# A change to a kernel

A Trainium2 kernel in raw Bass for eight cores. Each change is traced through the code before it is run; then its result is given, and at the end why.

## The inputs

From the reference program:

~~~python
D_MODEL = 1024
BATCH = 1
SEQ = 1024
DEPTH = 1
CHUNK = 64
Q_BLOCK = 128
HEAD_DIM = 64
N_SB_HEADS = 8
N_FOX_HEADS = 8
SB_WIDTH = N_SB_HEADS * HEAD_DIM
FOX_WIDTH = N_FOX_HEADS * HEAD_DIM
N_BRANCHES = 2
D_FF = 2816
CONV_WIDTH = 3
EPS = 1e-6
OFF_SB = 0
OFF_FOX = OFF_SB + 3 * SB_WIDTH
OFF_FORGET = OFF_FOX + 3 * FOX_WIDTH
OFF_GATE = OFF_FORGET + N_FOX_HEADS
IN_COLS = OFF_GATE + N_BRANCHES * D_MODEL
kernel_name = "hybrid_stickbreak_fox_convffn"
_drawn_inputs = setup_inputs
def setup_inputs(seed: int = 0) -> dict:
    key = jax.random.key(seed)
    ks = jax.random.split(key, 16)
    nrm = lambda k, shape, fan_in: jax.random.normal(k, shape, jnp.float32) * fan_in ** -0.5
    gain = lambda k, shape: 1.0 + 0.1 * jax.random.normal(k, shape, jnp.float32)
    return {
        "x": jax.random.normal(ks[0], (BATCH, SEQ, D_MODEL), jnp.float32),
        "g_mix": gain(ks[1], (DEPTH, D_MODEL)),
        "w_in": nrm(ks[2], (DEPTH, D_MODEL, IN_COLS), D_MODEL),
        "b_forget": jax.random.uniform(ks[3], (DEPTH, N_FOX_HEADS), jnp.float32, 1.0, 5.0),
        "b_gate": 0.01 * jax.random.normal(ks[4], (DEPTH, N_BRANCHES * D_MODEL), jnp.float32),
        "g_q": gain(ks[5], (DEPTH, HEAD_DIM)),
        "g_k": gain(ks[6], (DEPTH, HEAD_DIM)),
        "w_o_sb": nrm(ks[7], (DEPTH, SB_WIDTH, D_MODEL), SB_WIDTH),
        "w_o_fox": nrm(ks[8], (DEPTH, FOX_WIDTH, D_MODEL), FOX_WIDTH),
        "w_out": nrm(ks[9], (DEPTH, D_MODEL, D_MODEL), D_MODEL),
        "g_ffn": gain(ks[10], (DEPTH, D_MODEL)),
        "w_up": nrm(ks[11], (DEPTH, D_MODEL, 2 * D_FF), D_MODEL),
        "conv_w": nrm(ks[12], (DEPTH, CONV_WIDTH, 2 * D_FF), CONV_WIDTH),
        "conv_b": 0.01 * jax.random.normal(ks[13], (DEPTH, 2 * D_FF), jnp.float32),
        "w_down": nrm(ks[14], (DEPTH, D_FF, D_MODEL), D_FF),
    }
def setup_inputs(seed=0):
    import zlib
    import numpy as np
    out = dict(_drawn_inputs(seed))
    spreads = {}
    factors = {'b_gate': 25.936, 'g_q': 3.476, 'g_k': 3.37, 'conv_b': 8.0}
    for name, (base, spread) in spreads.items():
        noise = np.random.default_rng([zlib.crc32(name.encode()), seed]).standard_normal(out[name].shape)
        drawn = base * np.exp(spread * noise) if base else spread * noise
        out[name] = __import__('jax').numpy.asarray(drawn.astype(out[name].dtype))
    for name, factor in factors.items():
        out[name] = (out[name] * factor).astype(out[name].dtype)
    return out
~~~

## The kernel

This version passes the check below. Parts that the changes do not touch are left out, as marked.

~~~python
from contextlib import ExitStack
import concourse.bass as bass
from concourse import mybir
F32 = mybir.dt.float32
F32R = mybir.dt.float32r
ALU = mybir.AluOpType
ACT = mybir.ActivationFunctionType
NCORES = 8
P = 128
S = 1024
D = 1024
H = 8
# ... lines 13 to 16 left out
KT = D // P
TB = S // P
HALF = 512
# ... lines 20 to 23 left out
PAIRS = H // 2
W = 1024
RAWS, LATE_RAWS, RING = 6, 2, 3
WARM = 20
SB, FX = 0, 1
UNITS = 2 * (H + 1)
SB_HALO, FX_HALO = H, 2 * H + 1
# ... lines 31 to 38 left out
ORDER = [("v", SB, i) for i in range(4)]
# ... lines 40 to 54 left out
WIDX = {key: w for w, key in enumerate(ORDER)}
# ... lines 56 to 58 left out
ITEMS = []
for _i in range(4):
    ITEMS += [("x", 2 * _i), ("w", _i), ("x", 2 * _i + 1)]
ITEMS += [("w", w) for w in range(4, NW)]
ITEM_OF_W = {n: i for i, (kind, n) in enumerate(ITEMS) if kind == "w"}
ITEM_OF_X = {n: i for i, (kind, n) in enumerate(ITEMS) if kind == "x"}
def whole(w):
    return ORDER[w][0] in ("q", "gate", "branch", "out", "up")
SPLIT = [w for w in range(NW) if not whole(w)]
FIRST_DOWN = SPLIT.index(WIDX["down", 0])
def slot_of(w):
# ... lines 70 to 74 left out
        return ("ring", (FIRST_DOWN + late - RING - 2) % RING) if late < RING else ("x", late - RING)
    if RING <= n < RING + 2:
        return ("keys", n - RING)
# ... lines 78 to 90 stand in the diff
    if kind == "w" and whole(n):
        return None
    if kind == "x" or n < 4 or n >= WIDX["branch", 0] or ORDER[n] in (("k", 0), ("v", FX, 3)):
        return "vector"
    return "pool"
HIGH_COUNT = [sum(splitter(j) is not None for j in range(i + 1)) for i in range(len(ITEMS))]
LOW_COUNT = [sum(splitter(j) == splitter(i) for j in range(i + 1)) for i in range(len(ITEMS))]
def unit_index(a):
    return a if a < SB_HALO else a - 1
def build(nc, xt, wall, cols_in, mats_in, hmask_in, pad_in, out):
    cum_dram = nc.dram_tensor("neg_cum_forget", (H, S), F32, kind="Internal").ap()
    with ExitStack() as ctx:
# ... lines 103 to 106 left out
        def sem(name):
            return ctx.enter_context(nc.semaphore(name))
        raw = [sb(f"raw{j}", [P, W])[:] for j in range(RAWS)]
# ... lines 110 to 115 left out
        kk = sb("k_split", [P, 4, S], F32R)
# ... lines 117 to 126 left out
        stage_t = sb("stage", [P, KT * T])
        stage = [stage_t[:, HALF * c:HALF * c + HALF] for c in range(2)]
        o_t = sb("attn_out", [P, KT * T])
        o_full = o_t[:].rearrange("p (k t) -> p k t", k=KT)
        cum_t = sb("cum", [P, KT * T])
        cum = cum_t[:, 0:S]
# ... lines 133 to 137 left out
        halo_q = sb("halo_queries", [P, 2, HALO_AT + P], F32R)
# ... lines 139 to 150 left out
        gates_by = [t.rearrange("p (m b t) -> p m b t", m=n, b=2)[:, j] for t, n in (
            (prob_t[:, 3 * S - 6 * T:3 * S], 3), (qf_t[:], 2), (rms_t[:, 0:6 * T], 3)) for j in range(n)]
        gates = [gates_by[m // 2][:, m % 2, :] for m in range(2 * KT)]
        mix = cum_t[:].rearrange("p (k t) -> p k t", k=KT)
        h2 = rms_t[:].rearrange("p (k t) -> p k t", k=KT)
# ... lines 156 to 161 stand in the diff
        y_tmp = [stage_t[:, 2 * T * j:2 * T * (j + 1)].rearrange("p (b t) -> p b t", b=2) for j in range(4)]
        u_full = [stage_t[:, 4 * T + 2 * T * j:4 * T + 2 * T * (j + 1)].rearrange("p (c t) -> p c t", c=2) for j in range(2)]
        r2 = norm[:, 0:T]
# ... lines 165 to 168 left out
        pjb = [pj[:, 0:HALF], pj[:, HALF:]]
        tp, pv = tv[:, 0:HALF], tv[:, HALF:]
        turn_bank = [[t[:, 0:HALF], t[:, HALF:]] for t in sc]
        values_bank = [pv[:, 0:2 * P], pv[:, 2 * P:4 * P]]
        halo_ps = tp
        halo_low = [prob_t[:, 2 * S:2 * S + HALF], norm[:, 0:HALF]]
        halo_z = [cum_t[0:2 * H, 0:S], sc[FX_HALO % 2][0:2 * H, :]]
        v_bank = [pjb[0], pjb[1], sc[0][:, 0:HALF], sc[0][:, HALF:], sc[1][:, 0:HALF], sc[1][:, HALF:], tp, pjb[0]]
        q_bank = {SB: [sc[1][:, 0:HALF], sc[1][:, HALF:], tp, pjb[1]], FX: [pjb[0]] * PAIRS}
        trio = [t[:].rearrange("p (b n) -> p b n", b=2) for t in (pj, sc[0], sc[1])]
        out_bank = [trio[j][:, b, :] for j in (2, 0, 1) for b in range(2)]
        raw_in = [sem(f"raw_in{j}") for j in range(RAWS + LATE_RAWS)]
        w_high, low_v, low_g, w_used = sem("w_high"), sem("low_v"), sem("low_g"), sem("w_used")
        cols_sem, mats_sem, masks_sem, pad_sem = sem("cols_in"), sem("mats_in"), sem("masks_in"), sem("pad_in")
        ones_set, eps_set, gq_set = sem("ones_set"), sem("eps_set"), sem("gq_set")
        const_r, wf_high, wf_low = sem("const_r"), sem("wf_high"), sem("wf_low")
        squared, sq_added = sem("squared"), sem("sq_added")
        col_summed, row_summed, forget_done = sem("col_summed"), sem("row_summed"), sem("forget_done")
        col_ln, col_scale, row_ln, row_scale, own_scale = (sem(n) for n in ("col_ln", "col_scale", "row_ln", "row_scale", "own_sc"))
# ... lines 188 to 195 stand in the diff
        absd, expd, lned, summed, scanned, sb_w = (sem(n) for n in ("absd", "expd", "lned", "summed", "scanned", "sb_w"))
        fx_exp, inv_den, fx_w = sem("fx_exp"), sem("inv_den"), sem("fx_w")
        turned, pt_high, pt_low, pv_used = sem("turned"), sem("pt_high"), sem("pt_low"), sem("pv_used")
        half_out, o_sum, o_done = sem("half_out"), sem("o_sum"), sem("o_done")
        halo_q_set, halo_q_in, h_low, h_sum, h_masked = sem("halo_q_set"), sem("halo_q_in"), sem("h_low"), sem("h_sum"), sem("h_masked")
        hp_turned, hp_high, hp_low, hpv_done, hq_act, hq_dve, hq_picked, h_half, h_osum, h_odone = (sem(n) for n in (
            "hp_turned", "hp_high", "hp_low", "hpv_done", "hq_act", "hq_dve", "hq_picked", "h_half", "h_osum", "h_odone"))
        g_scaled, g_sig = sem("g_scaled"), sem("g_sig")
        y_mul, y_add = sem("y_mul"), sem("y_add")
        x_own_in, x2_done, x2_sq, ss_added, ss2, r2_ln, r2_done = (sem(n) for n in (
            "x_own_in", "x2_done", "x2_sq", "ss_added", "ss2", "r2_ln", "r2_done"))
        h2_done, u_normed = sem("h2_done"), sem("u_normed")
        u_tap2, u_tap1, u_conv, u_silu, a_full, a_high, a_low = (sem(n) for n in (
            "u_tap2", "u_tap1", "u_conv", "u_silu", "a_full", "a_high", "a_low"))
        half_done, out_copied, stored = sem("half_done"), [sem("out_copied0"), sem("out_copied1")], [sem("stored0"), sem("stored1")]
# ... lines 211 to 217 left out
        def low_done(i):
            return (low_g if splitter(i) == "pool" else low_v), LOW_COUNT[i]
        def split_ready(eng, w):
            eng.wait_ge(*low_done(ITEM_OF_W[w]))
        def prob(a):
            return prob_buf[2 if a == SB_HALO else a % 2]
# ... lines 224 to 230 left out
        def scores_of(a):
            return halo_z[(SB_HALO, FX_HALO).index(a)] if a in (SB_HALO, FX_HALO) else sc[a % 2][:]
        def halo_picked():
            return tp[:, 0:H * 33].rearrange("p (m e x) -> p m e x", e=2, x=33)[:, :, :, 0:32:8]
        def branch_of(a):
            return SB if a <= SB_HALO else FX
# ... lines 237 to 242 stand in the diff
        block = ctx.enter_context(nc.Block())
        @block.sync
        def _(sp):
            def load(i):
                j = RAW_PREV[i]
                if j is not None:
                    if splitter(j):
                        sp.wait_ge(*low_done(j))
                    else:
                        sp.wait_ge(w_used, ITEMS[j][1] + 1)
                    if ITEMS[j][0] == "x":
# ... lines 254 to 259 stand in the diff
            for i in range(3):
                load(i)
            sp.dma_start(mats[:], mats_in[:, 0:2, :]).then_inc(mats_sem, 16)
            sp.dma_start(stage_t[:, 0:2 * P].rearrange("p (a b) -> p a b", a=2), mats_in[:, 2:4, :]).then_inc(masks_sem, 16)
            sp.dma_start(hmask[:], hmask_in).then_inc(masks_sem, 16)
            sp.dma_start(o_t[0:H, 0:S], pad_in).then_inc(pad_sem, 16)
            for i in range(3, len(ITEMS)):
                if i == ITEM_OF_W[WIDX["k", 2]]:
                    sp.wait_ge(f_dve, 3)
                    sp.dma_start(cum_dram[:, :], cum[0:H, :]).then_inc(cum_stored, 16)
                if i == ITEM_OF_W[WIDX["out", 1]]:
                    sp.wait_ge(hq_picked, 2)
                    sp.dma_start(x_own, xt[:, :, OWN0:S].rearrange("k p t -> p k t")).then_inc(x_own_in, 16)
                load(i)
            sp.wait_ge(out_copied[1], 1)
            sp.dma_start(out[:, HALF:D], out_t[:, HALF:D]).then_inc(stored[1], 16)
            sp.wait_ge(stored[1], 16)
        @block.gpsimd
        def _(pool):
# ... lines 279 to 284 left out
            def halo_queries(p):
                pool.wait_ge(q_low, 3 if p >= PAIRS else 2 if p == PAIRS - 1 else 1)
                if p:
                    pool.wait_ge(halo_scored, p)
                else:
                    pool.wait_ge(halo_q_set, 1)
                for e in range(2):
                    at = halo_q[:, e, HALO_AT:HALO_AT + 64].rearrange("p (s k n) -> p s k n", s=2, n=8)[:, :, 0:HALO, 0]
                    o = pool.tensor_copy(at, qhl[:, p % PAIRS, e, :, 0:HALO].bitcast(F32))
                o.then_inc(halo_q_in, 1)
# ... lines 295 to 304 stand in the diff
        def _(pe):
            def plain(o, w, kts, moving, ready=None, first=0, last=KT - 1):
                i = ITEM_OF_W[w]
                pe.wait_ge(raw_in[RAW[i]], 16 * RAW_FILLS[i])
                for kt in kts:
                    if ready:
                        ready(kt)
                    mm = pe.matmul(o[:, 0:T], raw[RAW[i]][:, kt * P:(kt + 1) * P], moving[:, kt, :], start=kt == first, stop=kt == last)
# ... lines 313 to 318 left out
            def v_sb(t, kts):
                for kt in kts:
                    hi, lo = (a[:, HALF * (kt % 2):HALF * (kt % 2) + HALF] for a in parts(kt // 2))
                    mm = v_step(v_bank[t], t, kt, hi, lo, kt == 0, kt == KT - 1)
                    if t == TB - 1 and kt % 2 == 1:
                        mm.then_inc(w_used, 1)
# ... lines 325 to 331 left out
            def queries(br, p):
                w = WIDX["q", br, p]
                pe.wait_ge(own_scaled, KT)
                plain(q_bank[br][p], w, range(KT), x_scaled).then_inc(w_used, 1)
            def keys(p, c, kts):
                w = WIDX["k", p]
                split_ready(pe, w)
                hi, lo = (t.rearrange("p (k n) -> p k n", k=KT) for t in parts(w))
                for kt in kts:
                    xh, xl = (xhl[:, kt, s, HALF * c:HALF * c + HALF] for s in range(2))
                    pe.matmul(pjb[c], hi[:, kt, :], xh, start=kt == 0, stop=False)
                    pe.matmul(pjb[c], hi[:, kt, :], xl, start=False, stop=False)
                    mm = pe.matmul(pjb[c], lo[:, kt, :], xh, start=False, stop=kt == KT - 1)
                if kts[-1] == KT - 1:
                    mm.then_inc((k_half, w_used)[c], 1)
            def keys_norm(p, c):
                pe.wait_ge(k_sq, 2 * (p - PAIRS) + c + 1)
                if p == PAIRS:
                    pe.wait_ge(pt_high, 2 * H - 2)
                    pe.wait_ge(pt_low, 2 * H - 2)
                pe.matmul(norm_bank(p)[c], head_ones, norm[:, 0:HALF], start=True, stop=True).then_inc(k_norm, 1)
            def queries_norm():
                pe.wait_ge(q_sq, 1)
                pe.wait_ge(o_sum, 6)
                pe.wait_ge(h_sum, 1)
                pe.matmul(tp[:, 0:2 * T], head_ones, norm[:, 0:2 * T], start=True, stop=True)
# ... lines 358 to 365 stand in the diff
                if a >= 2:
                    pe.wait_ge(score_free, a - 1)
                    pe.wait_ge(pt_high, 2 * u - 2)
                    pe.wait_ge(pt_low, 2 * u - 2)
# ... lines 370 to 375 stand in the diff
                pe.matmul(o[:, S - P:S], identr[:], maskr[:, br, :], start=False, stop=True).then_inc(scored, 1)
            def score_halo(p):
                pe.wait_ge(halo_q_in, p + 1)
                if p == PAIRS:
                    pe.wait_ge(h_osum, 2)
                for a in heads_of(p):
                    h = unit_index(a) % H
                    for c in range(2):
                        at = HALO_AT - 64 * c - h
                        mm = pe.matmul(halo_ps, halo_q[:, h % 2, at:at + P], kk[:, k_slot(a), HALF * c:HALF * c + HALF],
                                       start=h == 0 and c == 0, stop=h == H - 1 and c == 1)
                mm.then_inc(halo_scored, 1)
# ... lines 388 to 391 left out
            def weights_ready(a):
                if branch_of(a) == SB:
                    pe.wait_ge(sb_w, a + 1)
                else:
                    pe.wait_ge(fx_w, a - SB_HALO)
# ... lines 397 to 402 left out
            def values(a):
# ... lines 404 to 408 left out
                for f in range(2):
                    pe.wait_ge(pt_high, 2 * u + f + 1)
                    pe.wait_ge(pt_low, 2 * u + f + 1)
# ... lines 412 to 436 left out
            def v_fx(n, kts=range(KT)):
# ... lines 438 to 441 left out
                elif n < 4:
                    pe.wait_ge(pt_high, 2 * H)
                    pe.wait_ge(pt_low, 2 * H)
# ... lines 445 to 448 left out
                for kt in kts:
# ... lines 450 to 453 left out
                    if t == TB - 1 and kt % 4 == 3:
                        mm.then_inc(w_used, 1)
                if t < TB - 1 and kts[-1] == KT - 1:
                    mm.then_inc(v_done, 1)
            def gate(m):
                w = WIDX["gate", m]
                if m < 9 and m % 3 != 1:
                    pe.wait_ge(k_ln, 2 * (m // 3 + 1) + 1 + GATE_BANK[m])
                else:
                    pe.wait_ge(g_scaled, max(n for n in range(m) if GATE_BANK[n] == GATE_BANK[m]) + 1)
                plain(pjb[GATE_BANK[m]], w, range(KT), x_scaled).then_inc(w_used, 1)
# ... lines 465 to 468 left out
            for part in range(3):
                if part == 1:
                    pe.wait_ge(*low_done(ITEM_OF_X[0]))
# ... lines 472 to 475 left out
            for kt in range(1, KT):
                pe.wait_ge(*low_done(ITEM_OF_X[kt]))
# ... lines 478 to 502 left out
            for p in range(PAIRS):
# ... lines 504 to 506 left out
                else:
                    pe.wait_ge(q_scaled, Q_AT[FX, p - 1] + 1)
                keys(p, 0, range(KT))
                if p == 0:
                    pe.wait_ge(f_summed, 2)
# ... lines 512 to 515 left out
                keys(p, 1, range(6))
                if p:
                    turn(a)
                keys(p, 1, range(6, KT))
                pe.wait_ge(k_staged, 2 * p + 1)
                queries(FX, p)
# ... lines 522 to 524 left out
                if p == 0:
                    pe.wait_ge(k_staged, 2)
                    queries(SB, PAIRS - 1)
# ... lines 528 to 535 stand in the diff
            pe.wait_ge(k_staged, 2 * PAIRS)
            keys(PAIRS, 1, range(6))
            turn(a)
            keys(PAIRS, 1, range(6, KT))
# ... lines 540 to 559 left out
            for p in range(PAIRS + 1, 2 * PAIRS):
# ... lines 561 to 566 left out
                keys(p, 0, range(KT))
                turn(a)
                if p == PAIRS + 1:
                    pe.wait_ge(v_low, 3 * TB)
                else:
# ... lines 572 to 584 stand in the diff
            gate(9)
            gate(10)
            turn(a)
            gate(11)
            values(a)
            turn(b)
            gate(12)
            values(b)
            gate(13)
            gate(14)
            halo_weigh(FX)
            gate(15)
            halo_values(FX)
            def branch(m, br):
                w = WIDX["branch", m]
                if m == 0:
                    pe.wait_ge(g_scaled, 2 * KT)
                elif m < 3:
                    pe.wait_ge(score_free, UNITS)
                    pe.wait_ge(pt_high, 4 * H)
                    pe.wait_ge(pt_low, 4 * H)
# ... lines 606 to 614 left out
            for m in range(KT):
                if m >= 3:
                    branch(m, SB)
                branch(m, FX).then_inc(w_used, 1)
# ... lines 619 to 629 left out
            for m in range(3):
                output(m, range(KT - 1, KT)).then_inc(w_used, 1)
            for m in range(3, KT):
                output(m, range(KT)).then_inc(w_used, 1)
# ... lines 634 to 637 left out
            def up(f, kts=range(KT)):
                for c in range(2):
# ... lines 640 to 649 left out
                    if kts[-1] == KT - 1:
                        mm.then_inc(w_used, 1)
            def down(f):
# ... lines 653 to 657 left out
                for c in range(2):
                    half = slice(HALF * c, HALF * c + HALF)
# ... lines 660 to 663 left out
                mm.then_inc(w_used, 1)
# ... lines 665 to 678 left out
        def _(act):
            high_at = [0]
            def square(i):
                w = ITEMS[i][1]
                act.activation(x_scaled[:, w, :], raw[RAW[i]][:, OWN0:S], ACT.Copy, scale=cols[:, CG_MIX + w:CG_MIX + w + 1]).then_inc(own_scaled, 1)
                if w >= 2:
                    act.wait_ge(sq_added, max(w - 2, 1))
                act.activation(prob_buf[w % 2], raw[RAW[i]], ACT.Square).then_inc(squared, 1)
            def high_to(n):
                for i in range(high_at[0], n):
# ... lines 689 to 692 left out
                    act.wait_ge(raw_in[RAW[i]], 16 * RAW_FILLS[i])
                    kind, w = ITEMS[i]
                    t = raw[RAW[i]]
                    if kind == "x":
                        act.activation(xhl[:, w, 0, :], t, ACT.Copy, scale=cols[:, CG_MIX + w:CG_MIX + w + 1]).then_inc(w_high, 1)
                    else:
                        if PREV[w] is not None:
                            act.wait_ge(w_used, PREV[w] + 1)
                        elif slot_of(w)[0] == "x":
                            act.wait_ge(w_used, WIDX["branch", 0])
                        act.activation(parts(w)[0], t, ACT.Copy).then_inc(w_high, 1)
# ... lines 704 to 708 left out
            def v_out(br, n):
                hh, t = divmod(n, TB)
                if br == SB:
                    if t < TB - 1:
                        act.wait_ge(v_done, t + 1)
                    else:
                        act.wait_ge(w_used, 4)
# ... lines 716 to 720 left out
                else:
                    act.wait_ge(w_used, WIDX["v", FX, 2 * hh] + 2)
# ... lines 723 to 725 left out
            def q_out(group):
# ... lines 727 to 732 left out
                for e, src in enumerate((slice(0, HD), slice(HD, P))):
                    for dst in (slice(0, HD), slice(HD, P)):
                        a = act.activation(qhl[dst, first:end, e, 0, :], qf[src, first:end, :], ACT.Copy)
                a.then_inc(q_high, 1)
            def k_out(p, c):
                if p < PAIRS:
                    act.wait_ge(k_staged, 2 * p + c + 1)
                else:
                    act.wait_ge(k_normed, 2 * (p - PAIRS) + c + 1)
                if p >= 2:
# ... lines 743 to 750 stand in the diff
                act.wait_ge(q_normed, 1)
                if n:
                    act.wait_ge(k_normed, n)
                act.activation(norm[:, 0:HALF], stage[c], ACT.Square).then_inc(k_sq, 1)
            def k_inverse(p, c):
                n = 2 * (p - PAIRS) + c
                act.wait_ge(k_norm, n + 1)
                act.activation(norm[:, 0:HALF], norm_bank(p)[c], ACT.Ln, scale=1.0 / HD, bias=eps).then_inc(k_ln, 1)
                act.wait_ge(k_ln, n + 1)
                act.activation(norm[:, 0:HALF], norm[:, 0:HALF], ACT.Exp, scale=-0.5).then_inc(k_inv, 1)
            def sb_exp(a):
                rows = slice(0, 2 * H if a == SB_HALO else P)
                if a == SB_HALO:
# ... lines 764 to 771 left out
            def sb_ln(a):
                rows = slice(0, 2 * H if a == SB_HALO else P)
                act.wait_ge(expd, a + 1)
                act.activation(prob(a)[rows, :], prob(a)[rows, :], ACT.Ln, bias=1.0).then_inc(lned, 1)
            def sb_end(a):
                rows = slice(0, 2 * H if a == SB_HALO else P)
                act.wait_ge(score_free, a + 1)
                act.activation(prob(a)[rows, :], prob(a)[rows, :], ACT.Exp).then_inc(sb_w, 1)
# ... lines 780 to 789 stand in the diff
                x = a - SB_HALO - 1
                rows = slice(0, 2 * H if a == FX_HALO else P)
# ... lines 792 to 799 stand in the diff
                    act.wait_ge(turned, k + 1)
                    if k >= 2:
                        act.wait_ge(pv_used, k - 1)
                    act.activation(pt[:, f, :, 0, :], turn_bank[a % 2][f].rearrange("p (k t) -> p k t", k=4), ACT.Copy).then_inc(pt_high, 1)
            def half_sum(a):
                u = unit_index(a)
                own, other = rows_of(a)
# ... lines 807 to 809 left out
                act.activation(otmp[own, :], values_bank[u % 2][other, :], ACT.Copy).then_inc(half_out, 1)
# ... lines 811 to 817 left out
            def halo_weights(br):
# ... lines 819 to 822 left out
                act.activation(pth[:, :, 0, :], tph, ACT.Copy).then_inc(hp_high, 1)
            def halo_copy(br):
                act.wait_ge(hpv_done, 2 * br + 1)
                act.activation(prob((SB_HALO, FX_HALO)[br])[0:4 * H, 0:HALF], tp[0:4 * H, :], ACT.Copy).then_inc(hq_act, 1)
            def halo_out(br):
# ... lines 828 to 832 left out
                act.activation(otmp_h[HD:P, :, :], pvh[0:HD, :, 1, :], ACT.Copy).then_inc(h_half, 1)
# ... lines 834 to 837 left out
            act.activation(wf[:, :, 0:4, :], wf_full, ACT.Copy).then_inc(wf_high, 1)
            high_to(13)
            act.wait_ge(col_summed, 1)
            act.activation(rcol, pv[:, 0:TB], ACT.Ln, scale=1.0 / D, bias=eps).then_inc(col_ln, 1)
# ... lines 842 to 848 left out
            act.activation(rms, sc[0][:], ACT.Ln, scale=1.0 / D, bias=eps).then_inc(row_ln, 1)
# ... lines 850 to 852 left out
            for c in range(2):
                act.wait_ge(forget_done, c + 1)
                act.activation(prob_buf[2][0:H, HALF * c:HALF * c + HALF], (pv, pjb[1])[c][4 * H:5 * H, :], ACT.Copy).then_inc(f_crossed, 1)
            act.wait_ge(f_scaled, 2)
            act.activation(prob_buf[2][0:H, :], prob_buf[2][0:H, :], ACT.Identity, bias=cols[0:H, C_BF:C_BF + 1]).then_inc(f_act, 1)
            act.wait_ge(f_act, 1)
            act.activation(cum[0:H, :], prob_buf[2][0:H, :], ACT.Abs).then_inc(f_act, 1)
            act.wait_ge(f_act, 2)
            act.activation(cum[0:H, :], cum[0:H, :], ACT.Exp, scale=-1.0).then_inc(f_act, 1)
            q_out(0)
            act.wait_ge(f_act, 3)
            act.activation(cum[0:H, :], cum[0:H, :], ACT.Ln, bias=1.0).then_inc(f_act, 1)
# ... lines 865 to 898 left out
            sb_ln(SB_HALO)
            sb_end(b)
            act.wait_ge(q_norm, 1)
            act.activation(norm[:, 0:2 * T], tp[:, 0:2 * T], ACT.Ln, scale=1.0 / HD, bias=eps)
            act.activation(norm[:, 2 * T:4 * T], pv[:, 0:2 * T], ACT.Ln, scale=1.0 / HD, bias=eps).then_inc(q_ln, 1)
# ... lines 904 to 906 left out
            turn_out(b)
            high_through("v", FX, 2)
            sb_end(SB_HALO)
            half_sum(b)
            k_square(PAIRS, 0)
            halo_weights(SB)
# ... lines 913 to 918 stand in the diff
            k_inverse(PAIRS, 1)
            k_out(PAIRS, 1)
            for n in range(2 * TB):
                if n == 2:
                    halo_out(SB)
                if n in (10, 13):
                    fx_weights(heads_of(PAIRS)[n // 13])
                v_out(FX, n)
                if n in (5, 8):
                    high_through(*(("v", FX, 3), ("k", PAIRS + 1))[n // 8])
            for p in range(PAIRS + 1, 2 * PAIRS):
                a, b = heads_of(p - 1)
                if p > PAIRS + 1:
                    fx_weights(a)
                if p > PAIRS + 1:
                    fx_weights(b)
                k_square(p, 0)
                turn_out(a)
                k_inverse(p, 0)
                k_out(p, 0)
                half_sum(a)
                k_square(p, 1)
                turn_out(b)
                k_inverse(p, 1)
                half_sum(b)
                k_out(p, 1)
                if p + 1 < 2 * PAIRS:
                    high_through("k", p + 1)
# ... lines 947 to 955 stand in the diff
            act.preload_act_table_set("sigmoid_and_others")
            half_sum(b)
            def sigmoid(m):
                n = CB_GATE + KT * (m % 2) + m // 2
                act.wait_ge(g_scaled, m + 1)
                act.activation(gates[m], gates[m], ACT.Sigmoid, bias=cols[:, n:n + 1]).then_inc(g_sig, 1)
            halo_weights(FX)
            for m in range(6):
                sigmoid(m)
            halo_copy(FX)
            for m in range(6, 12):
                sigmoid(m)
            halo_out(FX)
# ... lines 969 to 971 left out
            def channels_out(m):
                act.wait_ge(x2_done, m + 1)
                act.activation(h2[:, m, :], x2[:, m, :], ACT.Copy, scale=cols[:, CG_FFN + m:CG_FFN + m + 1]).then_inc(h2_done, 1)
# ... lines 975 to 980 left out
            act.activation(r2, out_bank[0][:, 0:T], ACT.Ln, scale=1.0 / D, bias=eps).then_inc(r2_ln, 1)
            act.wait_ge(r2_ln, 1)
            act.activation(r2, r2, ACT.Exp, scale=-0.5).then_inc(r2_done, 1)
            def conv_start(f):
# ... lines 985 to 987 left out
                for c in range(2):
                    n = c * FT + f
                    act.activation(u_conv_t[f % 2][:, c, :], u_full[f % 2][:, c, HALO:T], ACT.Identity,
                                   scale=cols[:, C_TAP[2] + n:C_TAP[2] + n + 1], bias=cols[:, C_CONV_B + n:C_CONV_B + n + 1]).then_inc(u_tap2, 1)
# ... lines 992 to 994 left out
            def act_out(f):
                act.wait_ge(a_full, f + 1)
                act.activation(act_t[:, f, 0, :], act_full[f % 2], ACT.Copy).then_inc(a_high, 1)
# ... lines 998 to 1012 left out
            act.activation(out_t[:, 0:HALF], tv[:, 0:HALF], ACT.Copy).then_inc(out_copied[0], 1)
            act.wait_ge(out_copied[0], 1)
            act.dma_start(out[:, 0:HALF], out_t[:, 0:HALF]).then_inc(stored[0], 16)
            act.wait_ge(stored[0], 16)
        @block.vector
        def _(dve):
            low_at = [0]
            def low_to(n):
                for i in range(low_at[0], n):
# ... lines 1022 to 1026 left out
                    if kind == "x":
                        dve.scalar_tensor_tensor(out=xhl[:, w, 1, :], in0=t, scalar=cols[:, CG_MIX + w:CG_MIX + w + 1],
                                                 in1=xhl[:, w, 0, :].bitcast(F32), op0=ALU.mult, op1=ALU.subtract).then_inc(low_v, 1)
                    else:
                        hi, lo = parts(w)
                        dve.tensor_tensor(lo, t, hi.bitcast(F32), ALU.subtract).then_inc(low_v, 1)
# ... lines 1033 to 1035 left out
            def v_out(br, n):
# ... lines 1037 to 1039 left out
                dve.wait_ge(v_high, n + 1 + (TB if br == FX else 0))
                dve.scalar_tensor_tensor(out=v[:, t, h, 1, :], in0=src.rearrange("p (h d) -> p h d", d=HD), scalar=rcol[:, t:t + 1],
                                         in1=v[:, t, h, 0, :].bitcast(F32), op0=ALU.mult, op1=ALU.subtract).then_inc(v_low, 1)
            def q_full(br, p):
                dve.wait_ge(w_used, WIDX["q", br, p] + 1)
# ... lines 1045 to 1048 left out
            def q_out(group):
                _, first, end = Q_GROUPS[group]
                dve.wait_ge(q_high, group + 1)
                for e, src in enumerate((slice(0, HD), slice(HD, P))):
                    for dst in (slice(0, HD), slice(HD, P)):
                        d = dve.tensor_tensor(qhl[dst, first:end, e, 1, :], qf[src, first:end, :], qhl[src, first:end, e, 0, :].bitcast(F32),
                                              ALU.subtract)
                d.then_inc(q_low, 1)
            def k_full(p, c):
                if c:
                    dve.wait_ge(w_used, WIDX["k", p] + 1)
                else:
                    dve.wait_ge(k_half, p + 1)
                dve.tensor_tensor(stage[c], pjb[c], rms[:, HALF * c:HALF * c + HALF], ALU.mult).then_inc(k_staged, 1)
            def k_normal(p, c):
                n = 2 * (p - PAIRS) + c + 1
                dve.wait_ge(k_inv, n)
# ... lines 1066 to 1077 stand in the diff
                dve.wait_ge(lned, a + 1)
                dve.scalar_tensor_tensor(out=pr, in0=s, scalar=0.0, in1=pr, op0=ALU.max, op1=ALU.add).then_inc(summed, 1)
                dve.wait_ge(summed, a + 1)
                dve.tensor_tensor_scan(pr[:, ::-1], pr[:, ::-1], pr[:, ::-1], 0.0, ALU.add, ALU.bypass).then_inc(scanned, 1)
            def sb_log(a):
                rows = slice(0, 2 * H if a == SB_HALO else P)
                pr = prob(a)[rows, :]
                dve.wait_ge(scanned, a + 1)
                dve.tensor_tensor(pr, scores_of(a), pr, ALU.subtract).then_inc(score_free, 1)
            def fx_bias(a):
                x = a - SB_HALO - 1
                rows = slice(0, 2 * H if a == FX_HALO else P)
                if a == FX_HALO:
                    dve.wait_ge(h_masked, 2)
                    dve.wait_ge(cum_halo_in, 16 * HALO)
# ... lines 1093 to 1100 stand in the diff
            def fx_weights(a):
                x = a - SB_HALO - 1
                rows = slice(0, 2 * H if a == FX_HALO else P)
                dve.wait_ge(fx_exp, x + 1)
# ... lines 1105 to 1112 stand in the diff
            def head_out(a):
                u = unit_index(a)
                own = rows_of(a)[0]
                dve.wait_ge(half_out, u + 1)
                dve.tensor_tensor(otmp[own, :], values_bank[u % 2][own, :], otmp[own, :], ALU.add).then_inc(o_sum, 1)
                dve.wait_ge(o_sum, u + 1)
                dve.tensor_tensor(o_full[own, u // 2, HALO:T], otmp[own, 0:P], otmp[own, P:2 * P], ALU.add).then_inc(o_done, 1)
            def halo_sum(br):
                dve.wait_ge(h_low, br + 1)
                if br:
                    dve.wait_ge(pt_high, 4 * H - 2)
                else:
                    dve.wait_ge(cum_stored, 16)
                for c in range(2):
                    rows = slice(64 * c, 64 * c + 2 * H)
                    d = dve.tensor_tensor(halo_z[br][:, HALF * c:HALF * c + HALF], halo_ps[rows, :], halo_low[br][rows, :], ALU.add)
                d.then_inc(h_sum, 1)
            def halo_mask(br):
                s = halo_z[br][:, OWN0:S]
# ... lines 1132 to 1135 left out
            def halo_weights(br):
                dve.wait_ge(hp_high, br + 1)
                tph = tp[:, 0:TB * 2 * H].rearrange("p (t r) -> p t r", t=TB)
                dve.tensor_tensor(pth[:, :, 1, :], tph, pth[:, :, 0, :].bitcast(F32), ALU.subtract).then_inc(hp_low, 1)
            def halo_copy(br):
                dve.wait_ge(hpv_done, 2 * br + 2)
                dve.tensor_copy(prob((SB_HALO, FX_HALO)[br])[0:4 * H, HALF:S], pv[0:4 * H, :]).then_inc(hq_dve, 1)
# ... lines 1143 to 1149 left out
            def gate(m):
                dve.wait_ge(w_used, WIDX["gate", m] + 1)
                if m == 0:
                    dve.wait_ge(hq_picked, 1)
                dve.tensor_tensor(gates[m], pjb[GATE_BANK[m]][:, 0:T], rown[:], ALU.mult).then_inc(g_scaled, 1)
# ... lines 1155 to 1159 left out
            dve.tensor_tensor(wf[:, :, 4, :], wf_full[:, :, 0, :], wf[:, :, 0, :].bitcast(F32), ALU.subtract).then_inc(wf_low, 1)
            def square_add(kt):
# ... lines 1162 to 1164 left out
                other = prob_buf[0] if kt == 1 else prob_buf[2]
                dve.tensor_tensor(prob_buf[2], other, prob_buf[kt % 2], ALU.add).then_inc(sq_added, 1)
# ... lines 1167 to 1174 left out
            dve.tensor_copy(rown[:], rms[:, OWN0:S]).then_inc(own_scale, 1)
# ... lines 1176 to 1178 left out
            for c in range(2):
                dve.wait_ge(f_crossed, c + 1)
                logits = prob_buf[2][0:H, HALF * c:HALF * c + HALF]
                dve.tensor_tensor(logits, (pv, pjb[1])[c][0:H, :], logits, ALU.add).then_inc(f_summed, 1)
                dve.wait_ge(f_summed, c + 1)
                dve.tensor_tensor(logits, logits, rms[0:H, HALF * c:HALF * c + HALF], ALU.mult).then_inc(f_scaled, 1)
            q_full(SB, 1)
            q_full(SB, 2)
            dve.wait_ge(f_act, 2)
            dve.tensor_scalar(prob_buf[2][0:H, :], prob_buf[2][0:H, :], 0.0, None, ALU.min).then_inc(f_dve, 1)
# ... lines 1189 to 1195 left out
            dve.wait_ge(f_act, 4)
            dve.wait_ge(f_dve, 1)
            dve.tensor_tensor_scan(cum[0:H, :], cum[0:H, :], prob_buf[2][0:H, :], 0.0, ALU.add, ALU.subtract).then_inc(f_dve, 1)
            dve.wait_ge(f_dve, 2)
            dve.wait_ge(pad_sem, 16)
            dve.tensor_tensor(cum[0:H, :], cum[0:H, :], o_t[0:H, 0:S], ALU.add).then_inc(f_dve, 1)
# ... lines 1202 to 1244 left out
            k_out(PAIRS, 1)
            a, b = heads_of(PAIRS)
            for n in range(2 * TB):
                if n == 2:
                    halo_out(SB)
                if n in (9, 12):
                    fx_bias((a, b)[n // 12])
                if n in (11, 14):
                    fx_weights((a, b)[n // 14])
                v_out(FX, n)
                if n == 5:
                    low_through("v", FX, 3)
            for p in range(PAIRS + 1, 2 * PAIRS):
                a, b = heads_of(p - 1)
# ... lines 1259 to 1298 stand in the diff
            gate(15)
            halo_copy(FX)
            halo_out(FX)
            for m in range(KT):
                t = y_tmp[m % 4]
                dve.wait_ge(w_used, WIDX["branch", m] + 1)
# ... lines 1305 to 1315 left out
            for m in range(KT):
                dve.wait_ge(w_used, WIDX["out", m] + 1)
# ... lines 1318 to 1328 left out
            def act_low(f):
                dve.wait_ge(a_high, f + 1)
                dve.tensor_tensor(act_t[:, f, 1, :], act_full[f % 2], act_t[:, f, 0, :].bitcast(F32), ALU.subtract).then_inc(a_low, 1)
            def tail_items(f):
                return min(ITEM_OF_W[WIDX["up", 1, f]] + TAIL_LEAD, len(ITEMS))
            for f in range(FT):
                s, u = u_full[f % 2], u_conv_t[f % 2]
                dve.wait_ge(w_used, WIDX["up", 1, f] + 1)
# ... lines 1337 to 1354 left out
            dve.wait_ge(w_used, NW)
            dve.tensor_copy(out_t[:, HALF:D], tv[:, HALF:]).then_inc(out_copied[1], 1)
def kernel(x, g_mix, w_in, b_forget, b_gate, g_q, g_k, w_o_sb, w_o_fox, w_out, g_ffn, w_up, conv_w, conv_b, w_down):
# ... lines 1358 to 1412 left out
    def given(name, shape):
        return nc.dram_tensor(name, shape, F32, kind="ExternalInput").ap()
# ... lines 1415 to 1428 left out
~~~

## The check

Each version is built for the chip and then run in the instruction-level simulator with its race detector on. The run must end, and the outputs must be finite and agree with the reference within bounds. A version can fail by a data race, a semaphore race, a deadlock, NaN or inf, wrong values, a read of memory that it has not written, or a refusal by the build. The simulator fills memory that was never written with NaN and refuses most reads of bytes that still belong to an earlier tile.

## Change 1, to the kernel above

~~~diff
--- before.py
+++ after.py
@@ -78,13 +78,19 @@
     return ("ring", n if n < RING else (n - RING - 2) % RING)
 PREV = [max([u for u in range(w) if slot_of(u) and slot_of(u) == slot_of(w)], default=None) for w in range(NW)]
 LATE_ITEM = [ITEM_OF_W[WIDX["out", RAWS]], ITEM_OF_W[WIDX["up", 0, 0]] + RAWS + 1]
+LOAN_ITEM, LOAN_END = ITEM_OF_W[WIDX["v", FX, 0]], ITEM_OF_W[WIDX["gate", 14]]
 RAW, _free = [], list(range(RAWS))
 for _i in range(len(ITEMS)):
+    if _i == LOAN_ITEM:
+        LOAN = _free.pop(0)
+    if _i == LOAN_END:
+        _free.insert(0, LOAN)
     if _i in LATE_ITEM:
         _free.insert(0, RAWS + LATE_ITEM.index(_i))
     RAW.append(_free.pop(0))
     _free.append(RAW[-1])
 RAW_PREV = [max([j for j in range(i) if RAW[j] == RAW[i]], default=None) for i in range(len(ITEMS))]
+LOAN_PREV = max(j for j in range(LOAN_ITEM) if RAW[j] == LOAN)
 RAW_FILLS = [sum(RAW[j] == RAW[i] for j in range(i + 1)) for i in range(len(ITEMS))]
 def splitter(i):
     kind, n = ITEMS[i]
@@ -156,6 +162,7 @@
         sq2 = [norm[:, T * j:T * j + T] for j in range(1, 4)]
         cum_halo = stage_t[0:2 * H, 0:S]
         act_t = v_t[:, 0:FT * 2 * P].rearrange("p (f s t) -> p f s t", f=FT, s=2)
+        cum_buf = [raw[LOAN], cum]
         raw += [o_t[:, 0:W], cum_t[:, 0:W]]
         x_own = prob_t[:, 0:KT * T].rearrange("p (k t) -> p k t", k=KT)
         x2 = prob_t[:, KT * T:2 * KT * T].rearrange("p (k t) -> p k t", k=KT)
@@ -188,8 +195,9 @@
         v_done, v_high, v_low = sem("v_done"), sem("v_high"), sem("v_low")
         own_scaled, q_scaled, q_high, q_low = (sem(n) for n in ("own_scaled", "q_scaled", "q_high", "q_low"))
         q_sq, q_norm, q_ln, q_inv, q_normed = (sem(n) for n in ("q_sq", "q_norm", "q_ln", "q_inv", "q_normed"))
-        f_crossed, f_summed, f_scaled, f_act, f_dve, cum_stored, cum_in, cum_halo_in = (sem(n) for n in (
-            "f_crossed", "f_summed", "f_scaled", "f_act", "f_dve", "cum_stored", "cum_in", "cum_halo_in"))
+        f_crossed, f_summed, f_scaled, f_act, f_dve, cum_stored, cum_halo_in = (sem(n) for n in (
+            "f_crossed", "f_summed", "f_scaled", "f_act", "f_dve", "cum_stored", "cum_halo_in"))
+        cum_in = [sem("cum_in0"), sem("cum_in1")]
         k_half, k_staged, k_sq, k_norm, k_ln, k_inv, k_normed, k_high, k_low = (sem(n) for n in (
             "k_half", "k_staged", "k_sq", "k_norm", "k_ln", "k_inv", "k_normed", "k_high", "k_low"))
         scored, halo_scored, score_free = sem("scored"), sem("halo_scored"), sem("score_free")
@@ -237,6 +245,9 @@
         def k_slot(a):
             u = unit_index(a)
             return 2 * (u // 2 % 2) + u % 2
+        def k_split_at(a, c):
+            u = unit_index(a)
+            return 4 * (u // 2) + 2 * c + u % 2 + 1
         def rows_of(a):
             lo, hi = slice(0, HD), slice(HD, P)
             return (lo, hi) if unit_index(a) % 2 == 0 else (hi, lo)
@@ -254,6 +265,8 @@
                         sp.wait_ge(squared, ITEMS[j][1] + 1)
                 elif i >= RAWS:
                     sp.wait_ge(w_used, WIDX["out", 0] if RAW[i] == RAWS else WIDX["up", 0, 0])
+                if i == LOAN_END:
+                    sp.wait_ge(score_free, SB_HALO + H)
                 kind, n = ITEMS[i]
                 sp.dma_start(raw[RAW[i]], xt[n] if kind == "x" else wall[n]).then_inc(raw_in[RAW[i]], 16)
             sp.dma_start(cols[:], cols_in).then_inc(cols_sem, 16)
@@ -295,10 +308,12 @@
             for i, (kind, w) in enumerate(ITEMS):
                 if splitter(i) == "pool":
                     hi, lo = parts(w)
-                    if ORDER[w][0] == "k" and ORDER[w][1] != PAIRS:
+                    if ORDER[w][0] == "k" and ORDER[w][1] > PAIRS:
                         halo_queries(ORDER[w][1] - 1)
                     pool.wait_ge(w_high, HIGH_COUNT[i])
                     pool.tensor_tensor(lo, raw[RAW[i]], hi.bitcast(F32), ALU.subtract).then_inc(low_g, 1)
+                    if ORDER[w][0] == "k" and ORDER[w][1] < PAIRS:
+                        halo_queries(ORDER[w][1] - 1)
                     if ORDER[w] in (("k", PAIRS - 1), ("k", 2 * PAIRS - 1)):
                         halo_queries(ORDER[w][1])
         @block.tensor
@@ -358,8 +373,6 @@
                 pe.matmul(pv[:, 0:2 * T], head_ones, norm[:, 2 * T:4 * T], start=True, stop=True).then_inc(q_norm, 1)
             def score(a):
                 u, br = unit_index(a), branch_of(a)
-                pe.wait_ge(k_high, u - u % 2 + 2)
-                pe.wait_ge(k_low, u - u % 2 + 2)
                 group = 3 if br == FX else 2 if u == 2 * PAIRS - 2 or u == 2 * PAIRS - 1 else 1
                 pe.wait_ge(q_high, group)
                 pe.wait_ge(q_low, group)
@@ -370,6 +383,8 @@
                 o = sc[a % 2]
                 m, e = u % H // 2, u % 2
                 for c in range(2):
+                    pe.wait_ge(k_high, k_split_at(a, c))
+                    pe.wait_ge(k_low, k_split_at(a, c))
                     keys_c = kk[:, k_slot(a), HALF * c:HALF * c + HALF]
                     pe.matmul(o[:, HALF * c:HALF * c + HALF], qhl[:, m, e, 0, HALO:T], keys_c, start=True, stop=False)
                     pe.matmul(o[:, HALF * c:HALF * c + HALF], qhl[:, m, e, 1, HALO:T], keys_c, start=False, stop=c == 0)
@@ -528,8 +543,9 @@
                 for n, u in enumerate(heads_of(p)):
                     score(u)
                     if p and not n:
+                        score_halo(p - 1)
                         values(b)
-                score_halo(p)
+            score_halo(PAIRS - 1)
             a, b = heads_of(PAIRS - 1)
             pe.wait_ge(q_scaled, 2 * PAIRS)
             keys(PAIRS, 0, range(KT))
@@ -572,13 +588,14 @@
                     pe.wait_ge(g_scaled, g)
                 keys(p, 1, range(4))
                 keys_norm(p, 0)
+                keys(p, 1, range(4, 6))
                 values(a)
-                keys(p, 1, range(4, KT))
+                keys(p, 1, range(6, KT))
                 turn(b)
                 gate(g)
                 keys_norm(p, 1)
+                gate(g + 1)
                 values(b)
-                gate(g + 1)
                 gate(g + 2)
                 score_pair(p)
             a, b = heads_of(2 * PAIRS - 1)
@@ -743,8 +760,7 @@
                     act.wait_ge(halo_scored, p - 1)
                 for a in heads_of(p):
                     r = rows_of(a)[0]
-                    o = act.activation(kk[r, k_slot(a), HALF * c:HALF * c + HALF], stage[c][r, :], ACT.Copy)
-                o.then_inc(k_high, 1)
+                    act.activation(kk[r, k_slot(a), HALF * c:HALF * c + HALF], stage[c][r, :], ACT.Copy).then_inc(k_high, 1)
             def k_square(p, c):
                 n = 2 * (p - PAIRS) + c
                 act.wait_ge(k_staged, 2 * p + c + 1)
@@ -780,10 +796,15 @@
             def load_cum(x):
                 act.wait_ge(cum_stored, 16)
                 if x < H:
-                    act.wait_ge(score_free, SB_HALO + 1 + x)
-                    act.dma_start(cum, cum_dram[x:x + 1, :].to_broadcast([P, S])).then_inc(cum_in, 16)
-                else:
-                    act.wait_ge(k_low, 4 * PAIRS)
+                    if x:
+                        act.wait_ge(score_free, SB_HALO + x)
+                    elif splitter(LOAN_PREV):
+                        act.wait_ge(*low_done(LOAN_PREV))
+                    else:
+                        act.wait_ge(w_used, ITEMS[LOAN_PREV][1] + 1)
+                    act.dma_start(cum_buf[x % 2], cum_dram[x:x + 1, :].to_broadcast([P, S])).then_inc(cum_in[x % 2], 16)
+                else:
+                    act.wait_ge(k_low, 8 * PAIRS)
                     for k in range(HALO):
                         act.dma_start(cum_halo[H * k:H * k + H, :], cum_dram[:, :]).then_inc(cum_halo_in, 16)
             def fx_weights(a):
@@ -792,8 +813,8 @@
                 act.wait_ge(score_free, a + 1)
                 act.activation(prob(a)[rows, :], prob(a)[rows, :], ACT.Exp, scale=-1.0, bias=row_max[rows, x:x + 1],
                                accum_out=den[rows, x:x + 1]).then_inc(fx_exp, 1)
-                if x + 1 < H:
-                    load_cum(x + 1)
+                if x + 2 < H:
+                    load_cum(x + 2)
             def turn_out(a):
                 for f in range(2):
                     k = 2 * unit_index(a) + f
@@ -913,6 +934,7 @@
             k_inverse(PAIRS, 0)
             q_out(2)
             load_cum(0)
+            load_cum(1)
             k_out(PAIRS, 0)
             k_square(PAIRS, 1)
             halo_copy(SB)
@@ -947,9 +969,9 @@
             a, b = heads_of(2 * PAIRS - 1)
             load_cum(H)
             fx_weights(a)
+            fx_weights(b)
+            turn_out(a)
             halo_lows(FX)
-            turn_out(a)
-            fx_weights(b)
             half_sum(a)
             turn_out(b)
             fx_weights(FX_HALO)
@@ -1066,12 +1088,12 @@
                 dve.scalar_tensor_tensor(out=stage[c], in0=stage[c], scalar=cols[:, C_GK:C_GK + 1], in1=norm[:, 0:HALF],
                                          op0=ALU.mult, op1=ALU.mult).then_inc(k_normed, 1)
             def k_out(p, c):
-                dve.wait_ge(k_high, 2 * p + c + 1)
                 for a in heads_of(p):
                     own, other = rows_of(a)
                     half = slice(HALF * c, HALF * c + HALF)
-                    d = dve.tensor_tensor(kk[other, k_slot(a), half], stage[c][own, :], kk[own, k_slot(a), half].bitcast(F32), ALU.subtract)
-                d.then_inc(k_low, 1)
+                    dve.wait_ge(k_high, k_split_at(a, c))
+                    dve.tensor_tensor(kk[other, k_slot(a), half], stage[c][own, :], kk[own, k_slot(a), half].bitcast(F32),
+                                      ALU.subtract).then_inc(k_low, 1)
             def sb_sum(a):
                 rows = slice(0, 2 * H if a == SB_HALO else P)
                 pr, s = prob(a)[rows, :], scores_of(a)
@@ -1093,8 +1115,8 @@
                     bias = cum_halo
                 else:
                     dve.wait_ge(scored, unit_index(a) + 1)
-                    dve.wait_ge(cum_in, 16 * (x + 1))
-                    bias = cum
+                    dve.wait_ge(cum_in[x % 2], 16 * (x // 2 + 1))
+                    bias = cum_buf[x % 2]
                 dve.wait_ge(turned, 2 * unit_index(a - 2 if a != SB_HALO + 2 else a - 4) + 2)
                 dve.tensor_tensor_reduce(out=prob(a)[rows, :], in0=scores_of(a), in1=bias[rows, :], scale=-1.0, scalar=3.0e38,
                                          op0=ALU.add, op1=ALU.min, accum_out=row_max[rows, x:x + 1]).then_inc(score_free, 1)
@@ -1105,8 +1127,8 @@
                 dve.reciprocal(rden[rows, x:x + 1], den[rows, x:x + 1]).then_inc(inv_den, 1)
                 dve.wait_ge(inv_den, x + 1)
                 dve.tensor_scalar(prob(a)[rows, :], prob(a)[rows, :], rden[rows, x:x + 1], None, ALU.mult).then_inc(fx_w, 1)
-            def turn_out(a):
-                for f in range(2):
+            def turn_out(a, halves=range(2)):
+                for f in halves:
                     dve.wait_ge(pt_high, 2 * unit_index(a) + f + 1)
                     dve.tensor_tensor(pt[:, f, :, 1, :], turn_bank[a % 2][f].rearrange("p (k t) -> p k t", k=4), pt[:, f, :, 0, :].bitcast(F32),
                                       ALU.subtract).then_inc(pt_low, 1)
@@ -1259,40 +1281,40 @@
                 g = 3 * (p - PAIRS - 1)
                 if p > PAIRS + 1:
                     fx_bias(a)
+                    fx_bias(b)
                     fx_weights(a)
-                    fx_bias(b)
+                    fx_weights(b)
                 k_full(p, 0)
-                if p > PAIRS + 1:
-                    fx_weights(b)
                 turn_out(a)
                 k_normal(p, 0)
                 k_out(p, 0)
                 k_full(p, 1)
                 head_out(a)
-                turn_out(b)
+                turn_out(b, [0])
                 gate(g)
+                turn_out(b, [1])
                 k_normal(p, 1)
+                gate(g + 1)
+                k_out(p, 1)
                 head_out(b)
-                k_out(p, 1)
-                gate(g + 1)
                 gate(g + 2)
             a, b = heads_of(2 * PAIRS - 1)
             fx_bias(a)
+            fx_bias(b)
             fx_weights(a)
             gate(9)
-            fx_bias(b)
+            fx_weights(b)
             turn_out(a)
             gate(10)
-            fx_weights(b)
-            head_out(a)
             halo_sum(FX)
             halo_mask(FX)
+            head_out(a)
+            turn_out(b)
+            gate(11)
             fx_bias(FX_HALO)
-            gate(11)
-            turn_out(b)
+            head_out(b)
+            gate(12)
             fx_weights(FX_HALO)
-            gate(12)
-            head_out(b)
             gate(13)
             halo_weights(FX)
             gate(14)
~~~

### Trace

**Step 1. The hunks in order.**
- Raw ring: one of six raw buffers, `LOAN`, leaves `_free` at the item of `("v", FX, 0)` and returns at `("gate", 14)`; `LOAN_PREV` is its last item.
- `cum_buf = [raw[LOAN], cum]`; `cum_in` becomes two semaphores.
- `k_split_at(a, c)`; `k_high` and `k_low` rise once per head and half.
- SP: the `LOAN_END` load also waits for `score_free`.
- Pool: `halo_queries` for SB pairs moves behind the subtract.
- PE: `score` waits per half; `score_halo(p-1)` runs in iteration p; `values` and `gate(g + 1)` move.
- ACT: `load_cum` runs two heads ahead; tail reordered.
- DVE: `k_out` per head; `fx_bias` double buffer; `turn_out` in halves; loop and tail reordered.

**Step 2. Does `k_split_at` match the increments?** ACT `k_out(p, c)` now increments inside `for a in heads_of(p)`. Pair 0: c=0 gives 1, 2 and c=1 gives 3, 4. The formula `4 * (u // 2) + 2 * c + u % 2 + 1` gives u=0: 1, 3; u=1: 2, 4. For FX a=9, u=8: 17 and 19; the last, u=15, c=1: 32. `load_cum(H)` waits for `8 * PAIRS` = 32, which is the total of 8 pairs × 2 × 2. Agreed.

DVE waits per head before reading that head's ACT copy, and its second wait covers both ACT reads of `stage[c]`. The next `k_full(p+1, c)` follows on the DVE queue, so ACT is finished with `stage[c]` by then. Whether an omitted line waits on the old scale of these counts cannot be seen.

**Step 3. Did the removed wait in `score` protect more than keys?** For units 0 and 1 there is no `score_free` wait, and `sc` earlier holds SB values and queries. The wait falls from the pair's last count to 1 or 2 for half 0. `q_low` at group 1 still stands, and `k_low` of 1 comes from DVE after `k_full`, which needs `rms`, made from `sc[0]`. The order of `v_out` and `q_full(SB, 0)` on DVE lies in omitted lines. For a >= 2 outside the first FX pair, `score_free` of a-1 and `pt_high`/`pt_low` of 2u-2 still guard the bank.

**Step 4. Can moving `score_halo` overwrite keys or close a cycle?** `kk` slots repeat every two pairs. ACT `k_out(2, c)` waits for `halo_scored` 1, now given in PE iteration 1 after `score` of a=2. It also waits for `k_staged` 5, which needs `keys(2, 0)`, issued by PE later still, so no new cycle exists. Both scores of pair 0 precede `score_halo(0)`, and matmuls complete in program order by the Trainium skill's TensorE page, so `halo_scored` covers every reader of the slot.

Pool: after k1's subtract, `halo_queries(0)`; after k2's, `halo_queries(1)` waits for `halo_scored` 1 from iteration 1; after k3's, `halo_queries(2)` and then (3) wait for 2 and 3, given in iterations 2 and 3. `keys(p)` needs only the subtract, now ahead of the wait. At p=3 PE waits for `halo_q_in` 3, which needs `halo_scored` 2, already issued. The FX pairs keep wait-first order.

The accumulation stays in `tp` with `start` only at h=0, c=0; printed SB-loop matmuls use `pjb`, `sc` and `pv`. `q_full(SB, 2)` must leave `tp` first; `halo_queries(0)` waits for `q_low` 1, and the shift makes the start later.

**Step 5. The loan: who writes and reads `raw[LOAN]`?** It is a [128, 1024] F32 view, as `cum` is. `load_cum(0)` waits for `low_done(LOAN_PREV)`, or for `w_used` if the item is whole. The low subtract itself waits for `w_high`, so both readers are finished. All split items before v FX 0 have had their ACT high copy, since `high_through("v", FX, 2)` precedes; hence ACT does not wait on its own later work.

`load_cum(1)` writes `cum`, whose rows 0:16 are the SB halo scores. It waits for `score_free` 9, given by `sb_log(SB_HALO)`, the last reader; the DRAM store is covered by `cum_stored`.

**Step 6. Reuse of the two buffers.** `fx_bias` of x lifts `score_free` to x+10. `load_cum(2)` waits for 10: x=0 finished. `load_cum(5)` waits for 13: x=3. `load_cum(7)` waits for 15: x=5. Calls stop at x=5, so all of 0 to 7 load. `cum_in[x % 2]` must reach 16·(x//2+1): x=0 16, x=3 32, x=7 64. Each semaphore has one DMA in flight, because the next is issued only after a bias that waited for the previous one. That meets the DMA page's warning about two transfers sharing one semaphore.

**Step 7. Returning the buffer.** SP waits for `score_free` 16, which is x=6, the last even head. That bias waited for its DMA, so writes and reads are over. Could the wait hang? `fx_bias(15)` comes before DVE `gate(9)`, and needs `score_pair(7)`, hence gates up to 8 and k7. Nothing printed makes it need gate 14 or a later item, assuming `ORDER` is in use order, which the `w_used` counts require. Five buffers make SP wait on item i-5, and consumers take items in that order.

**Step 8. PE against DVE in the FX loop, p=6, g=3.** PE issues `values(a)`, keys 6 to 7, `turn(b)`, `gate(3)`, `keys_norm(6, 1)`, `gate(4)`, `values(b)`, `gate(5)`. DVE issues `head_out(a)`, half 0 of `turn_out(b)`, `gate(3)`, half 1, `k_normal(6, 1)`, `gate(4)`, `k_out(6, 1)`, `head_out(b)`, `gate(5)`.

PE `gate(4)` waits for a scaled gate: at most gate 3, which DVE reaches after `turn(b)`. `k_normal(6, 1)` needs ACT `k_inverse(6, 1)` after `turn_out(b)`, both available. `values(b)` needs `pt_low` of both halves, issued before DVE `gate(4)`. ACT `half_sum(b)` precedes `k_out(6, 1)`, matching DVE's order. No cycle.

**Step 9. Bank `pv` with `head_out(b)` later.** Formerly `k_low` implied `head_out(b)`; now `score_pair` can run before it. `sc` and `pv` differ. The next `values(a)` waits for `fx_w`, made by DVE after `head_out(b)`, so PE cannot write `pv` during that read. `values(b)` waits for `pt_low`, after `head_out(a)`.

**Step 10. The tail.** ACT: weights a, b, `turn_out(a)`, `halo_lows(FX)`, `half_sum(a)`, `turn_out(b)`, halo weights, `half_sum(b)`. DVE: `turn_out(a)`, `gate(10)`, `halo_sum(FX)`, `head_out(a)`, `turn_out(b)`, `gate(11)`, `fx_bias(FX_HALO)`, `head_out(b)`, `gate(12)`. `halo_sum` writes `sc[1]`, freed by `pt_high` 30 and DVE's own turn. ACT's halo exponent needs `fx_bias(FX_HALO)`, which precedes DVE's wait for `half_sum(b)`. PE `gate(12)`, ahead of `values(b)`, needs at most gate 11, already scaled. `gate(14)` needs gate 12 or 13, neither blocked. The halo bias overwrites `prob_buf[1]` after `turned` 30.

**Step 11. Weighing.** No fault was found. The riskiest new access is the cumulative load into `raw[LOAN]`, closed in front by `act.wait_ge(w_used, ITEMS[LOAN_PREV][1] + 1)` and behind by `sp.wait_ge(score_free, SB_HALO + H)`. What remains is unseen waits on the rescaled counts and the unseen `ORDER`. The forecast is a pass.

Verdict before the run: it passes the check (chance of passing: 85 in 100).

### Result

The version failed with a data race.

~~~text
RaceCondition: Single-core race (core 0)
WRITE(scores1) without proper synchronization with prior op READ(scores1) which is DVE instruction #267, but this WRITE is only synchronized with DVE instructions through #265.
Prior Instruction I-4860 : DVE TensorTensor wait:S[pt_high]>=29 out=[dt.float32r@prob_turned_set+128:[[2080, 128], [256, 4], [1, 128]]] in=[dt.float32@scores1_set:[[1024, 128], [1, 512]], dt.float32@prob_turned_set:[[2080, 128], [256, 4], [1, 128]]] op=AluOpType.subtract  update:S[pt_low]++1
Current Instruction I-4867 : DVE TensorTensor wait:S[pt_high]>=30 out=[dt.float32@scores1_set:[[1024, 16], [1, 512]]] in=[dt.float32@turn_and_values_set:[[1024, 16], [1, 512]], dt.float32@norm_set:[[520, 16], [1, 512]]] op=AluOpType.add 
~~~

## Trying a fix

The message names two DVE instructions. The earlier one, #267, waits for `pt_high` 29: it is half 0 of `turn_out(a)` for unit 14 (a = 15) and reads `sc[1]`, that is `scores1`. The current one waits for `pt_high` 30: it is the c = 0 add of `halo_sum(FX)`, which writes rows 0 to 15 of the same columns. `pt_high` proves ACT's reads finished, not DVE's own, and queue order does not count. Formerly `fx_weights(b)` stood between them, and its wait on `inv_den`, raised by a later DVE instruction, covered both turn reads, as did `head_out(a)`. The change moved the former ahead of `turn_out(a)` and the latter behind `halo_sum(FX)`; `gate(10)` supplies no such wait. Step 10 took DVE's own turn as enough. The c = 1 add has the same slip against half 1. Both halves are complete at `pt_low` 2 * 14 + 2 = 30, so one wait in `halo_sum` serves and keeps the new order. The other reordered DVE calls that are printed show no equal gap.

~~~diff
--- before.py
+++ after.py
@@ -1144,4 +1144,5 @@
                 if br:
                     dve.wait_ge(pt_high, 4 * H - 2)
+                    dve.wait_ge(pt_low, 4 * H - 2)
                 else:
                     dve.wait_ge(cum_stored, 16)
~~~

`turn_out(a)` raises `pt_low` to 29 and 30 before `halo_sum(FX)`, and `turn_out(b)` comes later, so the wait for 30 covers exactly both reads of `scores1` and can be met without any later instruction. It brings no deadlock, no space and no new count. The remaining risk is a second race that the first one hid, most likely in the reordered tail or at omitted waits on the rescaled key counts; the printed lines show none. Chance of passing: 85 in 100.

The patched version passed the check.

The pass confirms that the wait for `pt_low` 30 is enough and can be met; the patched version was not run on a chip. It cures the fault: `halo_sum(FX)` now waits for both DVE turn reads before writing. All of change 1's new order stays; only the overlap of those reads with the halo add is given up. That no equal gap exists elsewhere is confirmed only for this check, and the c = 1 add was not tested alone.

## Why change 1 failed

The rule that decides the case comes from the message itself: DVE program order alone does not order a write behind an earlier DVE read; a semaphore wait or an explicit drain has to cover that read.

Before the change waits in two DVE calls did so. The `inv_den` wait in `fx_weights(b)` was for a reciprocal issued after both reads. The `half_out` wait in `head_out(a)` reached back through `half_sum(a)` to `values(a)`, which waits for `pt_low` of both halves; the wait of `half_sum(a)` for `values(a)` itself stands in left-out lines.

On a chip, not run: the Vector page says the DRAIN is no data-visibility fence, but its measurements are reads after writes. For this write after read, with half 1 and `gate(10)` between, harm looks unlikely, but that is inferred.

The trace in hindsight. Step 10 went wrong: "`halo_sum` writes `sc[1]`, freed by `pt_high` 30 and DVE's own turn." It looked for no semaphore that counts DVE's read, although the printed `turn_out` ends in `.then_inc(pt_low, 1)` and `halo_sum` waited only for `h_low` and `pt_high`. Both moves that removed the cover stand in the tail hunk. Step 9 did treat a delayed `head_out` as lost ordering, but only for `pv`, not for `sc[1]`. Step 11 then ranked the loaned buffer as the riskiest access and named only unseen lines as the remaining risk. Step 8's "matching DVE's order" is also false: DVE has `k_out(6, 1)` before `head_out(b)`, while ACT has `half_sum(b)` before `k_out(6, 1)`. By the printed waits no cycle follows, since `values(b)`, which `half_sum(b)` reads, needs neither of those DVE calls. These recounted numbers hold: `k_split_at` up to 32, `score_free` 16 for x = 6, `cum_in` up to 64.

To carry over. When a reorder on one VectorE queue takes away an instruction whose wait, on another engine or on a later VectorE instruction, stood between two accesses of the same bytes, at least one of them a write, look for a semaphore wait that still covers the earlier VectorE access; a count of another engine's reads does not do so by itself.
